# A change to a kernel

A Trainium2 kernel in Tile for eight cores. Each change is traced through the code before it is run; then its result is given, and at the end why.

## The inputs

From the reference program:

~~~python
D_MODEL = 1024
BATCH = 1
SEQ = 1024
DEPTH = 2
HEAD_DIM = 64
BLOCK = 128
WINDOW = 128
GRID_W = 64
A_HEADS = 6
A_KV_HEADS = 2
B_HEADS = 6
B_KV_HEADS = 2
C_HEADS = 6
C_V_DIM = 2 * HEAD_DIM
X_HEADS = 4
MEM_LEN = 256
REL_HEADS = 6
REL_BUCKETS = 32
REL_MAX_DIST = 128
ROPE_THETA = 10000.0
EPS = 1e-6
NEG_INF = -1e30
N_EVEN = (DEPTH + 1) // 2
N_ODD = DEPTH // 2
EVEN_MIX = (A_HEADS + B_HEADS + X_HEADS) * HEAD_DIM
ODD_MIX = C_HEADS * C_V_DIM + X_HEADS * HEAD_DIM
EVEN_SPLITS = (A_HEADS * HEAD_DIM, A_KV_HEADS * HEAD_DIM, A_KV_HEADS * HEAD_DIM,
               B_HEADS * HEAD_DIM, B_KV_HEADS * HEAD_DIM, B_KV_HEADS * HEAD_DIM,
               X_HEADS * HEAD_DIM, EVEN_MIX)
ODD_SPLITS = (C_HEADS * HEAD_DIM, C_HEADS * HEAD_DIM, C_HEADS * HEAD_DIM, C_HEADS * HEAD_DIM,
              C_HEADS * C_V_DIM, X_HEADS * HEAD_DIM, ODD_MIX)
EVEN_IN = sum(EVEN_SPLITS)
ODD_IN = sum(ODD_SPLITS)
kernel_name = "hybrid_window_axial_diff_encoder"
def setup_float32(seed: int = 0) -> dict:
    key = jax.random.key(0)
    ks = jax.random.split(key, 21)
    f32 = jnp.float32
    nrm = lambda k, shape, s: jax.random.normal(k, shape, f32) * s
    gain = lambda k, shape: 1.0 + 0.02 * jax.random.normal(k, shape, f32)
    dinv = D_MODEL ** -0.5
    return {
        "x": nrm(ks[0], (BATCH, SEQ, D_MODEL), 1.0),
        "mem": nrm(ks[1], (BATCH, MEM_LEN, D_MODEL), 1.0),
        "rel_bias": nrm(ks[2], (REL_BUCKETS, REL_HEADS), 0.5),
        "mem_norm": gain(ks[3], (D_MODEL,)),
        "final_norm": gain(ks[4], (D_MODEL,)),
        "even_norm": gain(ks[5], (N_EVEN, D_MODEL)),
        "even_w_in": nrm(ks[6], (N_EVEN, D_MODEL, EVEN_IN), dinv),
        "even_sink": nrm(ks[7], (N_EVEN, A_HEADS), 1.0),
        "even_q_norm": gain(ks[8], (N_EVEN, HEAD_DIM)),
        "even_k_norm": gain(ks[9], (N_EVEN, HEAD_DIM)),
        "even_w_mem_kv": nrm(ks[10], (N_EVEN, D_MODEL, 2 * X_HEADS * HEAD_DIM), dinv),
        "even_w_out": nrm(ks[11], (N_EVEN, EVEN_MIX, D_MODEL), EVEN_MIX ** -0.5),
        "odd_norm": gain(ks[12], (N_ODD, D_MODEL)),
        "odd_w_in": nrm(ks[13], (N_ODD, D_MODEL, ODD_IN), dinv),
        "odd_lambda_q1": nrm(ks[14], (N_ODD, HEAD_DIM), 0.1),
        "odd_lambda_k1": nrm(ks[15], (N_ODD, HEAD_DIM), 0.1),
        "odd_lambda_q2": nrm(ks[16], (N_ODD, HEAD_DIM), 0.1),
        "odd_lambda_k2": nrm(ks[17], (N_ODD, HEAD_DIM), 0.1),
        "odd_subln": gain(ks[18], (N_ODD, C_V_DIM)),
        "odd_w_mem_kv": nrm(ks[19], (N_ODD, D_MODEL, 2 * X_HEADS * HEAD_DIM), dinv),
        "odd_w_out": nrm(ks[20], (N_ODD, ODD_MIX, D_MODEL), ODD_MIX ** -0.5),
    }
def setup_float32(seed=0):
    import zlib
    import numpy as np
    out = dict(_drawn_inputs(seed))
    spreads = {}
    factors = {'mem_norm': 8.0,
     'final_norm': 23.778,
     'even_norm': 8.0,
     'even_sink': 8.0,
     'even_q_norm': 8.0,
     'even_k_norm': 8.0,
     'odd_norm': 4.071,
     'odd_lambda_q1': 200.0,
     'odd_subln': 200.0}
    for name, (base, spread) in spreads.items():
        noise = np.random.default_rng([zlib.crc32(name.encode()), seed]).standard_normal(out[name].shape)
        drawn = base * np.exp(spread * noise) if base else spread * noise
        out[name] = __import__('jax').numpy.asarray(drawn.astype(out[name].dtype))
    for name, factor in factors.items():
        out[name] = (out[name] * factor).astype(out[name].dtype)
    return out
def setup_inputs():
    return {k: jnp.asarray(v).astype(jnp.bfloat16) for k, v in setup_float32(0).items()}
~~~

## The kernel

This version passes the check below. Parts that the changes do not touch are left out, as marked.

~~~python
import math
from contextlib import ExitStack
import ml_dtypes
import numpy as np
import concourse.bass as bass
from concourse import mybir
from concourse.libnrt import PhysicalAddress, get_dma_mask_from_physical, logical_to_physical_core_id
F32 = mybir.dt.float32
BF16 = mybir.dt.bfloat16
F16 = mybir.dt.float16
ALU = mybir.AluOpType
ACTF = mybir.ActivationFunctionType
AX = mybir.AxisListType
PSUM = bass.MemoryType.PSUM
DRAM = bass.MemoryType.DRAM
NEG = -1e30
EPS = 1e-6
GROUPS = [list(range(8))]
LAM_INIT = 0.8 - 0.6 * math.exp(-0.3)
LINE = 2560
WL = 1664
def input_shard_spec():
    c8 = ("core_a", "core_b", "hbm")
    return {
        "x": (None, c8, None),
        "even_w_mem_kv": (None, None, c8),
        "odd_w_mem_kv": (None, None, c8),
    }
def _bucket(rel):
    n = np.abs(rel)
    nf = np.maximum(n, 1).astype(np.float32)
    large = 8 + (
        np.log(nf / np.float32(8)) / np.float32(math.log(16.0)) * np.float32(8)
    ).astype(np.int32)
    large = np.minimum(large, 15)
    return np.where(rel > 0, 16, 0) + np.where(n < 8, n, large)
def _onehot():
    m = np.zeros((33, LINE), np.float32)
    for x in range(2048):
        m[int(_bucket(np.array(1023 - x))), x] = 1.0
    for x in range(2048, 2560):
        rel = 255 - (x - 2048)
        row = int(_bucket(np.array(rel))) if abs(rel) <= 128 else 32
        m[row, x] = 1.0
    return m.astype(ml_dtypes.bfloat16)
def _rope():
    inv = 1.0 / (10000.0 ** (np.arange(0, 32, 2, dtype=np.float32) / 32))
    t = np.arange(1024)
    ang = np.concatenate(
        [(t // 64).astype(np.float32)[:, None] * inv, (t % 64).astype(np.float32)[:, None] * inv], -1
    )
    c, s = np.cos(ang).reshape(1024, 2, 1, 16), np.sin(ang).reshape(1024, 2, 1, 16)
    c = np.repeat(c, 2, axis=2).reshape(1024, 64)
    s = np.repeat(s, 2, axis=2).reshape(1024, 64)
    return np.concatenate([c, s], -1).astype(np.float32)
def chip_of(arm):
    rank = arm.logical % 8
    return rank, [
        PhysicalAddress.from_phys(logical_to_physical_core_id(arm.logical - rank + q, 0)) for q in range(8)
    ]
def kernel(tc, ins, outs):
    nc = tc.nc
    ET = mybir.EngineType
    with tc.manual_schedule(engines={ET.PE, ET.Activation, ET.DVE, ET.Pool, ET.SP}):
        _body(tc, nc, ins, outs[0])
def _body(tc, nc, ins, out):
    V, S, T, G = nc.vector, nc.scalar, nc.tensor, nc.gpsimd
    P = 128
    oh_d = nc.inline_tensor(_onehot(), "onehot_c")
# ... lines 70 to 75 left out
    vt_d = nc.inline_tensor(vt, "valid_c")
    with ExitStack() as es:
        cp = es.enter_context(tc.tile_pool(name="cp", bufs=1))
        wp = es.enter_context(tc.tile_pool(name="wp", bufs=2))
        ps_s = es.enter_context(tc.tile_pool(name="ps_s", bufs=2, space=PSUM))
        ps_t = es.enter_context(tc.tile_pool(name="ps_t", bufs=2, space=PSUM))
        ps_o = es.enter_context(tc.tile_pool(name="ps_o", bufs=2, space=PSUM))
        dp = es.enter_context(tc.tile_pool(name="dp", bufs=1, space=DRAM))
        def ctile(shape, dt, name, tag=None):
            return cp.tile(shape, dt, name=name, tag=tag or name)
        def s_tile(shape=(128, 1024)):
            return ps_s.tile(list(shape), F32, name="s", tag="s")
        def t_tile(shape, dt):
            return ps_t.tile(list(shape), dt, name="t", tag="t")
        def o_tile(n=512):
            return ps_o.tile([128, n], F32, name="o", tag="o")
        ld = nc.sync.dma_start
        win = ctile([128, 2, 384], F16, "win", "m5")
        ev = ctile([128, 8, 384], F16, "ev", "eva")
# ... lines 95 to 101 left out
        oh = ctile([33, WL], BF16, "oh", "m1")
        tab = ctile([33, 6], BF16, "tab")
        vtt = ctile([128, 2], F32, "vtt")
        sink = ctile([128, 6], BF16, "sink")
        w0kv = ctile([128, 8, 512], BF16, "w0kv", "t8")
        w0q = ctile([128, 8, 1024], BF16, "w0q", "wq")
        w0g = ctile([128, 8, 1024], BF16, "w0g", "wg")
        mb = ctile([128, 2, 1024], BF16, "mb", "m3")
        wm = ctile([128, 8, 128], BF16, "wm")
        w0d = ins["even_w_in"][0, :, :].rearrange("(k p) c -> p k c", p=128)
        w1d = ins["odd_w_in"][0, :, :].rearrange("(k p) c -> p k c", p=128)
        def ldw(dst, o, src, a, b, step):
            for k in range(0, 8, step):
                ld(out=dst[:, k:k + step, o:o + b - a], in_=src[:, k:k + step, a:b])
        def send(cc, sem, dst, src):
            inc = cc.remote_dma_broadcast_einops(dst, src, remote_sem=sem, repeat="R p f -> S p R f")
            cc.wait_inc(sem, inc, acquire=[dst])
        ld(out=xb[:], in_=ins["x"][0, :, :])
        V.memset(tab[:], NEG)
        warm = ctile([128, 512], F16, "warm", "q32")
        V.memset(warm[:], 0.0)
        S.dma_start(out=idb[:], in_=idb_d[:, :])
        S.dma_start(out=gn[0:8, :], in_=ins["even_norm"][0, :].rearrange("(k p) -> k p", p=128))
        S.dma_start(out=tab[0:32, :], in_=ins["rel_bias"][:, :])
        mhalf = ctile([128, 16], F32, "mhalf")
        G.memset(mhalf[:], -0.5)
        G.dma_start(out=gn[8:16, :], in_=ins["mem_norm"][:].rearrange("(k p) -> k p", p=128))
        G.dma_start(out=idh[:], in_=id_d[:, :])
        G.dma_start(out=gqk[:, 0, :], in_=ins["even_q_norm"][0:1, :].to_broadcast([128, 64]))
        G.dma_start(out=gqk[:, 1, :], in_=ins["even_k_norm"][0:1, :].to_broadcast([128, 64]))
        G.memset(win[:], 0.0)
        ones = ctile([128, 128], F16, "ones")
        G.memset(ones[:], 1.0)
        es0 = es.enter_context(ExitStack())
        cc0 = es0.enter_context(
            tc.collective(replica_groups=GROUPS, shared_outs=[win[:], ev[:], evm[:]], sems=3)
        )
        ld(out=oh[:, 1152:WL], in_=oh_d[:, 2048:LINE])
        ldw(w0kv, 0, w0d, 384, 640, 4)
        pid_s = nc.sync.partition_id()
        ld(out=rope[:].rearrange("p a b -> p (a b)"), in_=rope_d[bass.ds(pid_s * 128, 128), :])
        ldw(w0kv, 256, w0d, 1024, 1280, 4)
        ldw(w0q, 0, w0d, 0, 384, 4)
        ldw(w0q, 768, w0d, 1280, 1536, 4)
        wps = o_tile()
        def warm_pe(n, new=False):
            w = o_tile() if new else wps
            for _ in range(n):
                T.matmul(w[:], ones[:] if new else warm[:, 0:128], wo0[:, 0, 0:512] if new else warm[:], start=True, stop=True)
        def pow_mhalf(dst, src, w):
            G.tensor_tensor(dst, src, mhalf[:, 0:w], op=ALU.pow)
        def rsqrt_mean(dst, ss, n, w):
            V.tensor_scalar(dst, ss, 1.0 / n, EPS, op0=ALU.mult, op1=ALU.add)
            pow_mhalf(dst, dst, w)
        def sumsq(src, dst):
            junk = wp.tile([128, 1024], F16, name="junk", tag="e", bufs=4)
            S.activation(junk[:], src, ACTF.Square, accum_out=dst)
        def copy_out(eng, dst, src):
            if eng is S:
                S.activation(dst, src, ACTF.Copy)
            else:
                eng.tensor_copy(dst, src)
        warm_pe(4)
        ssx = ctile([128, 4], F32, "ssx")
        rx = ctile([128, 4], F32, "rx")
        rx8 = ctile([128, 2], F32, "rx8")
# ... lines 168 to 178 left out
        V.tensor_copy(xT[:], tp[:])
        V.tensor_scalar(rx[:, 0:1], ssx[:, 0:1], 1.0 / 1024, EPS, op0=ALU.mult, op1=ALU.add)
        pow_mhalf(rx[:, 0:1], rx[:, 0:1], 1)
        for k in range(8):
            if k % 3 == 2:
                G.tensor_scalar(hi0[:, k, :], xT[:, k, :], gT[:, k:k + 1], None, op0=ALU.mult)
            else:
                S.activation(hi0[:, k, :], xT[:, k, :], ACTF.Copy, scale=gT[:, k:k + 1])
        line_sb = ctile([6, WL], BF16, "line_sb", "m2")
        line_d = dp.tile([6, 1152], BF16, name="line_d")
        lineA_d = dp.tile([6, 512], BF16, name="lineA_d")
        def bias_line(a, b, n):
            lp = o_tile()
            T.matmul(lp[0:6, 0:b - a], tab[:], oh[:, a:b], start=True, stop=True)
            copy_out(V if n else S, line_sb[:, a:b], lp[0:6, 0:b - a])
            warm_pe(n)
        bias_line(1152, WL, 3)
        ld(out=lineA_d[:], in_=line_sb[:, 1152:WL])
        biasA = ctile([128, 6, 384], BF16, "biasA", "m6")
        lA_ap = lineA_d[:]
        ld(out=biasA[:], in_=bass.AP(lA_ap.tensor, lA_ap.offset, [[1, 128], [512, 6], [1, 384]]))
        ld(out=vtt[:], in_=vt_d[bass.ds(pid_s, 1), :].to_broadcast([128, 2]))
        ld(out=sink[:], in_=ins["even_sink"][0:1, :].to_broadcast([128, 6]))
        for k in range(8):
            V.scalar_tensor_tensor(
                lo0[:, k, :], xT[:, k, :], gT[:, k:k + 1], hi0[:, k, :], op0=ALU.mult, op1=ALU.subtract
            )
        V.tensor_scalar(rx8[:, 0:1], rx[:, 0:1], 0.125, None, op0=ALU.mult)
        V.tensor_scalar(rx8[:, 1:2], rx[:, 0:1], 0.5, None, op0=ALU.mult)
        rt = ctile([128, 2, 2, 64], F32, "rt")
        for qk in (1, 0):
            for cs in range(2):
                V.scalar_tensor_tensor(
                    rt[:, qk, cs, :], rope[:, cs, :], 0.125 if qk == 0 else 1.0, gqk[:, qk, :],
                    op0=ALU.mult, op1=ALU.mult,
                )
        payA = ctile([128, 384], F16, "payA")
        payB = ctile([128, 384], F16, "payB")
        paym = ctile([128, 384], F16, "paym")
        def proj_hi(ps, w, a, b, klo):
            for k in range(8):
                T.matmul(ps[:, 0:b - a], hi0[:, k, :], w[:, k, a:b], start=(k == 0), stop=(k == 7 and klo == 0))
        def proj_lo(ps, w, a, klo):
            for k in range(8):
                T.matmul(ps[:, 0:klo], lo0[:, k, :], w[:, k, a:a + klo], start=False, stop=(k == 7))
        def rope_combine(dst, t1, t2):
            d = dst.rearrange("p h (s t q) -> p (h s) t q", s=2, t=2)
            a = t1.rearrange("p h (s t q) -> p (h s) t q", s=2, t=2)
            b = t2.rearrange("p h (s t q) -> p (h s) t q", s=2, t=2)
            V.tensor_tensor(d[:, :, 0, :], a[:, :, 0, :], b[:, :, 1, :], op=ALU.subtract)
            V.tensor_tensor(d[:, :, 1, :], b[:, :, 0, :], a[:, :, 1, :], op=ALU.add)
        ka = s_tile((128, 512))
        kb = s_tile((128, 512))
        k32 = ctile([128, 2, 64], F32, "k32")
        bk32 = ctile([128, 2, 64], F32, "bk32")
        rk32 = ctile([128, 2, 64], F32, "rk32")
        ssk = ctile([128, 2], F32, "ssk")
        rsk = ctile([128, 2], F32, "rsk")
        kt = ctile([128, 2, 2, 64], F32, "kt")
        kst = ctile([128, 4, 2, 64], F16, "kst")
        def k_T(a, dst):
            tk = t_tile([128, 2, 128], F16)
            for i in range(2):
                T.transpose(tk[:, i, :], kst[:, a + i, :, :].rearrange("p a b -> p (a b)"), idh[:])
            V.tensor_copy(dst, tk[:].rearrange("p a b -> p (a b)"))
        proj_hi(ka, w0kv, 0, 256, 128)
        proj_lo(ka, w0kv, 0, 128)
        S.activation(k32[:], ka[:, 0:128], ACTF.Copy, scale=rx[:, 0:1])
        S.activation(payA[:, 256:384], ka[:, 128:256], ACTF.Copy, scale=rx[:, 0:1])
        V.tensor_copy(kst[:, 0:2, 0, :], k32[:])
        V.tensor_tensor(kst[:, 0:2, 1, :], k32[:], kst[:, 0:2, 0, :], op=ALU.subtract)
        proj_hi(kb, w0kv, 256, 512, 128)
        k_T(0, payA[:, 0:256])
        proj_lo(kb, w0kv, 256, 128)
        for arm in tc.SwitchCoreId([mybir.EngineType.Pool], n=128):
            rank, chip = chip_of(arm)
            arrive = 0
            for d in (-1, 1):
                if 0 <= rank + d < 8:
                    to = chip[rank + d]
                    cc0.remote_dma(
                        win[:, (1 - d) // 2, :], payA[:], remote_sem=cc0.sems[0],
                        pid=to.pnc, routing_id=to.rid,
                        dma_engine_mask=get_dma_mask_from_physical(chip[rank].phys, to.phys),
                    )
                    arrive += get_dma_mask_from_physical(to.phys, chip[rank].phys).bit_count()
            cc0.wait_inc(cc0.sems[0], arrive, acquire=[win[:]])
        V.tensor_copy(w0q[0:1, 0, 384:392], payA[0:1, 0:8])
        ldw(w0q, 384, w0d, 640, 1024, 4)
        S.activation(bk32[:], kb[:, 0:128], ACTF.Copy, scale=rx[:, 0:1])
        ksq = wp.tile([128, 1024], F32, name="ksq", tag="big", bufs=2)
        for h in range(2):
            S.activation(ksq[:, h * 64:h * 64 + 64], bk32[:, h, :], ACTF.Square, accum_out=ssk[:, h:h + 1])
        S.activation(payB[:, 256:384], kb[:, 128:256], ACTF.Copy, scale=rx[:, 0:1])
        for cs in range(2):
            V.tensor_tensor(
                kt[:, cs, :, :], bk32[:], rt[:, 1, cs:cs + 1, :].to_broadcast([128, 2, 64]), op=ALU.mult
            )
        rope_combine(rk32[:], kt[:, 0, :, :], kt[:, 1, :, :])
        rsqrt_mean(rsk[:], ssk[:], 64, 2)
        for h in range(2):
            V.tensor_scalar(kst[:, 2 + h, 0, :], rk32[:, h, :], rsk[:, h:h + 1], None, op0=ALU.mult)
            V.scalar_tensor_tensor(
                kst[:, 2 + h, 1, :], rk32[:, h, :], rsk[:, h:h + 1], kst[:, 2 + h, 0, :],
                op0=ALU.mult, op1=ALU.subtract,
            )
        qa = s_tile((128, 512))
        proj_hi(qa, w0q, 0, 384, 384)
        proj_lo(qa, w0q, 0, 384)
        q32 = ctile([128, 6, 64], F32, "q32", "q32")
        bq32 = ctile([128, 6, 64], F32, "bq32")
        S.activation(q32[:], qa[:, 0:384], ACTF.Copy, scale=rx8[:, 0:1])
        k_T(2, payB[:, 0:256])
        send(cc0, cc0.sems[1], ev[:], payB[:])
        V.tensor_copy(mb[0:1, 0, 0:8], payB[0:1, 0:8])
        for t in range(2):
            ld(out=mb[:, t, :], in_=ins["mem"][0, t * 128:(t + 1) * 128, :])
        ld(out=oh[:, 0:1152], in_=oh_d[:, bass.ds(pid_s * 128, 1152)])
        ldw(w0g, 0, w0d, 1536, 2560, 1)
        ld(out=wm[:, :, 0:64], in_=ins["even_w_mem_kv"][0, :, :].rearrange("(k p) c -> p k c", p=128))
        ld(out=wm[:, :, 64:128], in_=ins["odd_w_mem_kv"][0, :, :].rearrange("(k p) c -> p k c", p=128))
        wo0 = ctile([128, 8, 1024], BF16, "wo0", "wo")
        wo0d = ins["even_w_out"][0, :, :].rearrange("(k p) c -> p k c", p=128)
        ldw(wo0, 0, wo0d, 0, 1024, 1)
        w1kv = [ctile([128, 8, 384], BF16, f"w1kv{i}", f"evo{i}") for i in range(4)]
        for i in range(4):
            ldw(w1kv[i], 0, w1d, 768 + 384 * i, 1152 + 384 * i, 4)
        g1 = ctile([128, 1024], BF16, "g1", "gx")
        ld(out=g1[:], in_=ins["odd_norm"][0:1, :].to_broadcast([128, 1024]))
        lv = ctile([128, 4, 64], BF16, "lv")
        for i, n in enumerate(("odd_lambda_q1", "odd_lambda_k1", "odd_lambda_q2", "odd_lambda_k2")):
            ld(out=lv[:, i, :], in_=ins[n][0:1, :].to_broadcast([128, 64]))
        sub = ctile([128, 128], BF16, "sub")
        ld(out=sub[:], in_=ins["odd_subln"][0:1, :].to_broadcast([128, 128]))
        w1q = ctile([128, 8, 1024], BF16, "w1q", "wq")
        ldw(w1q, 0, w1d, 0, 768, 2)
        ldw(w1q, 768, w1d, 2304, 2560, 4)
        w1g = ctile([128, 8, 1024], BF16, "w1g", "wg")
        ldw(w1g, 0, w1d, 2560, 3584, 1)
        qT = ctile([128, 16, 2, 128], F16, "qT", "t8")
        def q_split(src, nh):
            qs = wp.tile([128, 6, 2, 2, 64], F16, name="qs", tag="qs", bufs=2)
            V.tensor_copy(qs[:, 0:nh, 0, 0, :], src)
            V.tensor_tensor(qs[:, 0:nh, 1, 0, :], src, qs[:, 0:nh, 0, 0, :], op=ALU.subtract)
            G.tensor_copy(qs[:, 0:nh, 0, 1, :], qs[:, 0:nh, 0, 0, :])
            G.tensor_copy(qs[:, 0:nh, 1, 1, :], qs[:, 0:nh, 1, 0, :])
            return qs
        def q_T(qs, a, n, h0, eng):
            tq = t_tile([128, n, 2, 128], F16)
            for j in range(n):
                for hl in range(2):
                    T.transpose(tq[:, j, hl, :], qs[:, a + j, hl, :, :].rearrange("p a b -> p (a b)"), idh[:])
            copy_out(eng, qT[:, h0:h0 + n, :, :], tq[:])
        qsA = q_split(q32[:], 6)
        V.tensor_scalar(biasA[:, :, 256:384], biasA[:, :, 256:384], vtt[:, 0:1], None, op0=ALU.add)
        V.tensor_scalar(biasA[:, :, 0:128], biasA[:, :, 0:128], vtt[:, 1:2], None, op0=ALU.add)
        qb = s_tile((128, 512))
        proj_hi(qb, w0q, 384, 768, 384)
        q_T(qsA, 0, 3, 0, S)
        q_T(qsA, 3, 3, 3, S)
        proj_lo(qb, w0q, 384, 384)
        S.activation(bq32[:], qb[:, 0:384], ACTF.Copy, scale=rx[:, 0:1])
        ssq = ctile([128, 6], F32, "ssq")
        rsq = ctile([128, 6], F32, "rsq")
        sqj = ctile([128, 6, 64], F32, "sqj")
        V.tensor_tensor(sqj[:], bq32[:], bq32[:], op=ALU.mult)
        V.tensor_reduce(ssq[:], sqj[:], axis=AX.X, op=ALU.add)
        rsqrt_mean(rsq[:], ssq[:], 64, 6)
        t1 = ctile([128, 6, 64], F32, "t1", "sqj")
        t2 = ctile([128, 6, 64], F32, "t2", "t2")
        bqr = ctile([128, 6, 64], F32, "bqr", "q32")
        mT = ctile([128, 8, 256], BF16, "mT", "m4")
        tms = [None, None]
        def mem_T(kk):
            tms[kk] = t_tile([128, 4, 256], BF16)
            for k in range(4):
                for t in range(2):
                    c = (kk * 4 + k) * 128
                    T.transpose(tms[kk][:, k, t * 128:(t + 1) * 128], mb[:, t, c:c + 128], idb[:])
        def mem_copy(kk):
            S.activation(mT[:, kk * 4:kk * 4 + 4, :], tms[kk][:], ACTF.Copy)
        nsink = ctile([128, 6], F32, "nsink")
        V.tensor_scalar(nsink[:], sink[:], -1.0, None, op0=ALU.mult)
        y0 = ctile([128, 1024], F16, "y0", "n3")
        def exp_rows(dst, src, nm, l, scale=1.0):
            S.activation(dst, src, ACTF.Exp, bias=nm, scale=scale, accum_out=l)
        def e_tile():
            return wp.tile([128, 1024], F16, name="e", tag="e", bufs=4)
        def et_tile():
            return wp.tile([128, 8, 128], F16, name="et", tag="et", bufs=3)
        def probs_T(e, nt, eng):
            tt = t_tile([128, 8, 128], F16)
            for t in range(nt):
                T.transpose(tt[:, t, :], e[:, t * 128:(t + 1) * 128], idh[:])
            et = et_tile()
            copy_out(eng, et[:, 0:nt, :], tt[:, 0:nt, :])
            return et
        def run_units(units, lag_t, lag_pv, after=()):
# ... lines 377 to 390 left out
        def nothing(st=None):
            return st
        def scale_gate(yt, o, r, sg, yc, nh):
            n = nh * 64
            tmp = wp.tile([128, 6, 64], F32, name="ftmp", tag="ftmp", bufs=1)
            V.tensor_tensor(
                tmp[:, 0:nh, :], o[:, 0:n].rearrange("p (h c) -> p h c", h=nh),
                r.unsqueeze(2).to_broadcast([128, nh, 64]), op=ALU.mult,
            )
            G.tensor_tensor(
                yt[:, yc:yc + n], tmp[:, 0:nh, :].rearrange("p h c -> p (h c)"), sg[:, yc:yc + n], op=ALU.mult
            )
        def gate_unit(hT, wf, rhalf, sg):
            def s():
# ... lines 405 to 411 left out
                th = wp.tile([128, 1024], F32, name="th", tag="big", bufs=2)
                S.activation(th[:], gps[:], ACTF.Tanh, scale=rhalf)
                zr = wp.tile([128, 1024], F32, name="zr", tag="big", bufs=2)
                S.activation(zr[:], gps[:], ACTF.Copy, scale=rhalf)
                return th, zr
            def stt(x):
                V.scalar_tensor_tensor(sg[:], x[0][:], 1.0, x[1][:], op0=ALU.add, op1=ALU.mult)
            return s, stt
        def cross_unit(qTf, mkTf, mvf, sg, yt, k=None):
            lx = wp.tile([128, 4], F32, name="xl", tag="xl")
            def s():
                xs = s_tile((128, 4, 256))
                for h in range(4):
                    terms = qTf(h)
                    for i, lh in enumerate(terms):
                        T.matmul(xs[:, h, :], lh, mkTf(h), start=(i == 0), stop=(i == len(terms) - 1))
                mx = wp.tile([128, 4], F32, name="xmx", tag="xmx")
                V.tensor_reduce(mx[:], xs[:], axis=AX.X, op=ALU.max, negate=True)
                return xs, mx
            def ex(x):
                xs, mx = x
                e = e_tile()
                for h in range(4):
                    exp_rows(e[:, h * 256:(h + 1) * 256], xs[:, h, :], mx[:, h:h + 1], lx[:, h:h + 1])
                return e
            def t(e):
                return probs_T(e, 8, S)
            def pv(et):
                o = o_tile()
                for h in range(4):
                    for t in range(2):
                        T.matmul(
                            o[:, h * 64:h * 64 + 64], et[:, h * 2 + t, :], mvf(h, t), start=(t == 0), stop=(t == 1)
                        )
                V.reciprocal(lx[:], lx[:])
                if k is not None:
                    V.tensor_scalar(lx[:], lx[:], k, None, op0=ALU.mult)
                scale_gate(yt, o, lx[:], sg, 768, 4)
# ... lines 450 to 455 left out
        def a_unit(hp):
            a = hp * 2
            def s():
                sp = s_tile((128, 2, 512))
                for j in range(2):
                    h = a + j
                    kv = h // 3
                    sj = sp[:, j, 0:384].rearrange("p (b c) -> p b c", b=3)
                    c = kv * 128
                    for hl in range(2):
                        T.matmul(
                            sj[:, 1, :], qT[:, h, hl, :], payA[:, c:c + 128], start=(hl == 0), stop=(hl == 1)
                        )
                    for hl in range(2):
                        T.matmul(
                            sj[:, 0::2, :], qT[:, h, hl, :], win[:, :, c:c + 128], start=(hl == 0), stop=(hl == 1)
                        )
                sa = wp.tile([128, 2, 384], F32, name="sa", tag="big", bufs=2)
                for j in range(2):
                    h = a + j
                    V.tensor_tensor_reduce(
                        sa[:, j, :], sp[:, j, 0:384], biasA[:, h, ::-1], -1.0, 3e38, ALU.add, ALU.min, nmA[:, h:h + 1]
                    )
                V.tensor_tensor(nmA[:, a:a + 2], nmA[:, a:a + 2], nsink[:, a:a + 2], op=ALU.min)
                return sa
            def ex(sa):
                e = e_tile()
                for j in range(2):
                    h = a + j
                    exp_rows(e[:, j * 384:(j + 1) * 384], sa[:, j, :], nmA[:, h:h + 1], lA[:, h:h + 1], scale=-1.0)
                return e
            def t(e):
                return probs_T(e, 6, V)
            def pv(et):
                if hp == 0:
                    oA[0] = o_tile()
                o = oA[0]
                for j in range(2):
                    h = a + j
                    kv = h // 3
                    c = 256 + kv * 64
                    for t, v in enumerate((win[:, 0, :], payA[:], win[:, 1, :])):
                        T.matmul(
                            o[:, h * 64:h * 64 + 64], et[:, j * 3 + t, :], v[:, c:c + 64],
                            start=(t == 0), stop=(t == 2),
                        )
            return s, ex, t, pv
# ... lines 503 to 507 left out
            def s():
                sp = s_tile()
                for j in range(2):
                    for hl in range(2):
                        T.matmul(
                            sp[:, j * 512:(j + 1) * 512], qT[:, 6 + h, hl, :],
                            ev[:, 4 * j:4 + 4 * j, kv * 128:128 + kv * 128],
                            start=(hl == 0), stop=(hl == 1),
                        )
                V.tensor_reduce(nmB[:, h:h + 1], sp[:], axis=AX.X, op=ALU.max, negate=True)
                return sp
            def ex(sp):
                e = e_tile()
                exp_rows(e[:], sp[:], nmB[:, h:h + 1], lB[:, h:h + 1])
                return e
            def t(e):
                return probs_T(e, 8, S if h in (1, 3) else V)
# ... lines 525 to 551 left out
        def mem_keys():
            G.tensor_copy(
                mk1n[:].rearrange("p t h c -> p h t c"),
                evm[:, 0:4, 256:384].rearrange("p h (t c) -> p h t c", t=2),
            )
            G.tensor_copy(mv1[:], evm[:, 4:8, 256:384])
            G.memset(qT1[:], 0.0)
            tmk = t_tile([128, 4, 256], F16)
            for h in range(4):
                for t in range(2):
                    T.transpose(tmk[:, h, t * 128:(t + 1) * 128], evm[:, h, t * 128:t * 128 + 128], idh[:])
            V.tensor_copy(mkT0[:], tmk[:])
        def mem_keys1():
            tmk1 = t_tile([128, 2, 256], F16)
            for pr in range(2):
                for t in range(2):
                    T.transpose(
                        tmk1[:, pr, t * 128:(t + 1) * 128],
                        mk1n[:, t, 2 * pr:2 * pr + 2, :].rearrange("p a b -> p (a b)"), idh[:],
                    )
            S.activation(mkT1[:], tmk1[:], ACTF.Copy)
# ... lines 573 to 575 left out
        def chunk_T(i, a, b, eng):
            dt, ident = (F16, idh) if i == 0 else (BF16, idb)
            ty = t_tile([128, b - a, 128], dt)
            for k in range(a, b):
                T.transpose(ty[:, k - a, :], ys[i][:, k * 128:(k + 1) * 128], ident[:])
            copy_out(eng, yTs[i][:, a:b, :], ty[:])
        pps = [None, None]
        def out_mm(i, wo, ks, js=(0, 1), start=False, stop=False):
            for j in js:
                if start:
                    pps[j] = s_tile((128, 512))
                for k in ks:
                    T.matmul(
                        pps[j][:], yTs[i][:, k, :], wo[:, k, j * 512:(j + 1) * 512],
                        start=(start and k == ks[0]), stop=(stop and k == ks[-1]),
                    )
# ... lines 592 to 595 left out
            sg0, y0,
        )
        au = [a_unit(h) for h in range(3)]
        ea0 = au[0][0]()
        V.tensor_tensor(t1[:], bq32[:], rt[:, 0, 0:1, :].to_broadcast([128, 6, 64]), op=ALU.mult)
        V.tensor_tensor(t2[:], bq32[:], rt[:, 0, 1:2, :].to_broadcast([128, 6, 64]), op=ALU.mult)
        rope_combine(bqr[:], t1[:], t2[:])
        xp = s_tile((128, 512))
        proj_hi(xp, w0q, 768, 1024, 256)
        proj_lo(xp, w0q, 768, 256)
        xq32 = ctile([128, 4, 64], F32, "xq32")
        S.activation(xq32[:], xp[:, 0:256], ACTF.Copy, scale=rx8[:, 0:1])
        mem_T(0)
        mem_copy(0)
        ea0 = au[0][1](ea0)
        V.tensor_tensor(bqr[:], bqr[:], rsq[:].unsqueeze(2).to_broadcast([128, 6, 64]), op=ALU.mult)
        qsB = q_split(bqr[:], 6)
        mem_T(1)
        mem_copy(1)
        ea1 = au[1][0]()
        ea1 = au[1][1](ea1)
        for t in range(2):
            sumsq(mb[:, t, :], ssx[:, 1 + t:2 + t])
        ta0 = au[0][2](ea0)
        q_T(qsB, 0, 3, 6, V)
        q_T(qsB, 3, 3, 9, V)
        ea2 = au[2][0]()
        ea2 = au[2][1](ea2)
        V.tensor_tensor(seA[:], nmA[:], nsink[:], op=ALU.subtract)
        S.activation(seA[:], seA[:], ACTF.Exp)
        rsqrt_mean(rx[:, 1:3], ssx[:, 1:3], 1024, 2)
        bias_line(0, 512, 0)
        bias_line(512, 1024, 0)
        ta1 = au[1][2](ea1)
        qsX = q_split(xq32[:], 4)
        hm = ctile([128, 2, 8, 256], F16, "hm", "t12")
        for k in range(8):
            S.activation(hm[:, 0, k, :], mT[:, k, :], ACTF.Copy, scale=gT[:, 8 + k:9 + k])
            V.scalar_tensor_tensor(
                hm[:, 1, k, :], mT[:, k, :], gT[:, 8 + k:9 + k], hm[:, 0, k, :], op0=ALU.mult, op1=ALU.subtract
# ... lines 636 to 641 left out
        ld(out=line_d[:], in_=line_sb[:, 0:1152])
# ... lines 643 to 685 left out
        def lam_a():
            for i in range(2):
                V.tensor_tensor(lprod[:, i, :], lv[:, 2 * i, :], lv[:, 2 * i + 1, :], op=ALU.mult)
            V.tensor_reduce(lsum[:], lprod[:], axis=AX.X, op=ALU.add)
            S.activation(lexp[:], lsum[:], ACTF.Exp)
# ... lines 691 to 703 left out
        def sm(i):
            st[i] = un[i][0]()
        def ex(i):
            st[i] = un[i][1](st[i])
        def tr(i):
            st[i] = un[i][2](st[i])
        def pv(i):
            un[i][3](st[i])
# ... lines 712 to 739 left out
        out_mm(0, wo0, [0, 1, 2, 3, 4], start=True)
# ... lines 741 to 744 left out
        out_mm(0, wo0, [5], stop=True)
# ... lines 746 to 760 left out
        def half(t, j):
            return t[:, j * 512:(j + 1) * 512]
        def add_sq(xout, xin, i, j):
            V.tensor_tensor(half(xout, j), pps[j][:], half(xin, j), op=ALU.add)
            junk = wp.tile([128, 1024], F16, name="junk", tag="e", bufs=4)
            S.activation(junk[:, 0:512], half(xout, j), ACTF.Square, accum_out=ss1[:, 2 * i + j:2 * i + j + 1])
        def x_rsqrt(i):
            V.tensor_tensor(ss1[:, 2 * i:2 * i + 1], ss1[:, 2 * i:2 * i + 1], ss1[:, 2 * i + 1:2 * i + 2], op=ALU.add)
            rsqrt_mean(r1[:, 2 * i:2 * i + 1], ss1[:, 2 * i:2 * i + 1], 1024, 1)
        add_sq(x1, xb, 0, 0)
        G.tensor_tensor(half(h1, 0), half(x1, 0), half(g1, 0), op=ALU.mult)
        add_sq(x1, xb, 0, 1)
        V.tensor_tensor(half(h1, 1), half(x1, 1), half(g1, 1), op=ALU.mult)
# ... lines 774 to 782 left out
        def proj1_T(ps, w, o, blocks):
            for i in blocks:
                for k in range(8):
                    T.matmul(
                        ps[:, i * 128:(i + 1) * 128], w[:, k, o + i * 128:o + (i + 1) * 128], hT1[:, k, :],
                        start=(k == 0), stop=(k == 7),
                    )
# ... lines 790 to 815 left out
        evo = [ctile([128, 8, 256], BF16, f"evo{i}", f"evo{i}") for i in range(4)]
# ... lines 817 to 819 left out
        ld(out=gf[:], in_=ins["final_norm"][:].unsqueeze(0).to_broadcast([128, 1024]))
# ... lines 821 to 840 left out
        def gate_half(j):
            gps = o_tile()
            for k in range(8):
                T.matmul(gps[:], hT1[:, k, :], w1g[:, k, j * 512:(j + 1) * 512], start=(k == 0), stop=(k == 7))
            S.activation(half(th1, j), gps[:], ACTF.Tanh, scale=r1[:, 1:2])
            return gps
        def gate_stt(j, gps):
            V.scalar_tensor_tensor(half(sg1, j), half(th1, j), 1.0, gps[:], op0=ALU.add, op1=ALU.mult)
            a, n = (0, 4) if j == 0 else (512, 2)
            s3 = sg1[:, a:a + n * 128].rearrange("p (h e) -> p h e", h=n)
            G.tensor_tensor(s3, s3, gsub[:].unsqueeze(1).to_broadcast([128, n, 128]), op=ALU.mult)
# ... lines 852 to 864 left out
        def c_unit(h):
            def s(i):
# ... lines 867 to 874 left out
                sb = wp.tile([128, 1024], F32, name="sb", tag="big", bufs=2)
# ... lines 876 to 879 left out
            def ex(x):
                e, sb, j12 = x
                exp_rows(e[:], sb[:], nmC[:, j12:j12 + 1], lC[:, j12:j12 + 1], scale=-1.0)
            def diag(es_):
                l1, l2 = lC[:, h:h + 1], lC[:, 6 + h:7 + h]
                E = V if h == 5 else G
                V.reciprocal(cC[:, h:h + 1], l2)
                E.tensor_tensor(cC[:, h:h + 1], cC[:, h:h + 1], l1, op=ALU.mult)
                d2 = wp.tile([128, 128], F16, name="d2", tag="d2")
                E.tensor_scalar(d2[:], idh[:], cC[:, h:h + 1], lam[:, 2:3], op0=ALU.mult, op1=ALU.mult)
                G.tensor_tensor(elC[:, h:h + 1], l1, l1, op=ALU.mult)
                G.tensor_scalar(elC[:, h:h + 1], elC[:, h:h + 1], lam[:, 3:4], None, op0=ALU.mult)
                return d2
            def t_half(es_, d2, et, half):
                tt = t_tile([128, 4, 128], F32)
                for t in range(4):
                    c = (half * 4 + t) * 128
                    T.matmul(tt[:, t, :], es_[0][0][:, c:c + 128], diag1[:], start=True, stop=False)
                    T.matmul(tt[:, t, :], es_[1][0][:, c:c + 128], d2[:], start=False, stop=True)
                copy_out(S if half == 0 else V, et[:, half * 4:half * 4 + 4, :], tt[:])
            def pv(et):
                oC[h] = o_tile(128)
                o = oC[h][:]
                for t in range(8):
                    T.matmul(
                        o, et[:, t, :], ev1v[:, t, h * 128:(h + 1) * 128], start=(t == 0), stop=(t == 7)
                    )
                sqj1 = wp.tile([128, 128], F32, name="sqj1", tag="sqj1")
                S.activation(sqj1[:], o, ACTF.Square, accum_out=ssC[:, h:h + 1])
            def fin():
                rv = rvC[:, h:h + 1]
                G.tensor_scalar(rv, ssC[:, h:h + 1], 1.0 / 128, elC[:, h:h + 1], op0=ALU.mult, op1=ALU.add)
                pow_mhalf(rv, rv, 1)
                G.tensor_tensor(rv, rv, r1[:, 1:2], op=ALU.mult)
            def fin_y():
                c = h * 128
                V.scalar_tensor_tensor(
                    y1[:, c:c + 128], oC[h][:], rvC[:, h:h + 1], sg1[:, c:c + 128],
                    op0=ALU.mult, op1=ALU.mult,
                )
# ... lines 920 to 978 left out
        V.tensor_tensor(half(xg, 1), half(x2, 1), half(gf, 1), op=ALU.mult)
        S.activation(fo[0][:], half(xg, 0), ACTF.Copy, scale=r1[:, 2:3])
        V.tensor_scalar(fo[1][:], half(xg, 1), r1[:, 2:3], None, op0=ALU.mult)
        for arm in tc.SwitchCoreId([mybir.EngineType.Pool, mybir.EngineType.SP], n=128):
# ... lines 983 to 995 left out
            if rank == 0:
                cc2.wait_entry_barrier(synchronizes=[e[:] for e in evo])
                for i in range(4):
                    cc2.wait_inc(cc2.sems[i], sum(m.bit_count() for m in masks[1:]), acquire=[evo[i][:]])
                    ld(
                        out=out[0, 128:1024, i * 256:(i + 1) * 256].rearrange("(r p) f -> p r f", p=128),
# ... lines 1002 to 1005 left out
~~~

## The check

Each version is built for the chip and then run in the instruction-level simulator with its race detector on. The run must end, and the outputs must be finite and agree with the reference within bounds. A version can fail by a data race, a semaphore race, a deadlock, NaN or inf, wrong values, a read of memory that it has not written, or a refusal by the build. The simulator fills memory that was never written with NaN and refuses most reads of bytes that still belong to an earlier tile. Tile gives a tile its slot at its first write; tiles of one tag take their slots in the order in which the code first writes them, while other ready work may be reordered; a deadlock over slots is found when the kernel is built. The race detector takes semaphore waits and drains, with what follows from them, as order. Queue order serves between TensorE's matmuls and transposes, except in the row-tile case below; on another engine it does not order a compute instruction's write after an earlier compute instruction's read, whatever the distance. It also counts as data races, when nothing orders them, two engines on one PSUM bank and 32-partition quadrant, reads included; two matmuls from different row tiles of one tiling mode into one bank and quadrant; and two Pool instructions in which different Q7 cores both read or both write the same 16 partitions, the cores being counted from each operand's start partition. A wait on an engine's compute instruction covers its earlier compute instructions. Most reads of SBUF or PSUM bytes last written under another tensor's name are refused, padding included.

## Change 1, to the kernel above

~~~diff
--- before.py
+++ after.py
@@ -140,9 +140,7 @@
         ldw(w0kv, 0, w0d, 384, 640, 4)
         pid_s = nc.sync.partition_id()
         ld(out=rope[:].rearrange("p a b -> p (a b)"), in_=rope_d[bass.ds(pid_s * 128, 128), :])
-        ldw(w0kv, 256, w0d, 1024, 1280, 4)
         ldw(w0q, 0, w0d, 0, 384, 4)
-        ldw(w0q, 768, w0d, 1280, 1536, 4)
         wps = o_tile()
         def warm_pe(n, new=False):
             w = o_tile() if new else wps
@@ -184,6 +182,7 @@
                 G.tensor_scalar(hi0[:, k, :], xT[:, k, :], gT[:, k:k + 1], None, op0=ALU.mult)
             else:
                 S.activation(hi0[:, k, :], xT[:, k, :], ACTF.Copy, scale=gT[:, k:k + 1])
+        biasA = ctile([128, 6, 384], BF16, "biasA", "m6")
         line_sb = ctile([6, WL], BF16, "line_sb", "m2")
         line_d = dp.tile([6, 1152], BF16, name="line_d")
         lineA_d = dp.tile([6, 512], BF16, name="lineA_d")
@@ -194,11 +193,8 @@
             warm_pe(n)
         bias_line(1152, WL, 3)
         ld(out=lineA_d[:], in_=line_sb[:, 1152:WL])
-        biasA = ctile([128, 6, 384], BF16, "biasA", "m6")
-        lA_ap = lineA_d[:]
-        ld(out=biasA[:], in_=bass.AP(lA_ap.tensor, lA_ap.offset, [[1, 128], [512, 6], [1, 384]]))
-        ld(out=vtt[:], in_=vt_d[bass.ds(pid_s, 1), :].to_broadcast([128, 2]))
-        ld(out=sink[:], in_=ins["even_sink"][0:1, :].to_broadcast([128, 6]))
+        ldw(w0kv, 256, w0d, 1024, 1280, 4)
+        ldw(w0q, 384, w0d, 640, 1024, 4)
         for k in range(8):
             V.scalar_tensor_tensor(
                 lo0[:, k, :], xT[:, k, :], gT[:, k:k + 1], hi0[:, k, :], op0=ALU.mult, op1=ALU.subtract
@@ -227,8 +223,6 @@
             b = t2.rearrange("p h (s t q) -> p (h s) t q", s=2, t=2)
             V.tensor_tensor(d[:, :, 0, :], a[:, :, 0, :], b[:, :, 1, :], op=ALU.subtract)
             V.tensor_tensor(d[:, :, 1, :], b[:, :, 0, :], a[:, :, 1, :], op=ALU.add)
-        ka = s_tile((128, 512))
-        kb = s_tile((128, 512))
         k32 = ctile([128, 2, 64], F32, "k32")
         bk32 = ctile([128, 2, 64], F32, "bk32")
         rk32 = ctile([128, 2, 64], F32, "rk32")
@@ -241,80 +235,6 @@
             for i in range(2):
                 T.transpose(tk[:, i, :], kst[:, a + i, :, :].rearrange("p a b -> p (a b)"), idh[:])
             V.tensor_copy(dst, tk[:].rearrange("p a b -> p (a b)"))
-        proj_hi(ka, w0kv, 0, 256, 128)
-        proj_lo(ka, w0kv, 0, 128)
-        S.activation(k32[:], ka[:, 0:128], ACTF.Copy, scale=rx[:, 0:1])
-        S.activation(payA[:, 256:384], ka[:, 128:256], ACTF.Copy, scale=rx[:, 0:1])
-        V.tensor_copy(kst[:, 0:2, 0, :], k32[:])
-        V.tensor_tensor(kst[:, 0:2, 1, :], k32[:], kst[:, 0:2, 0, :], op=ALU.subtract)
-        proj_hi(kb, w0kv, 256, 512, 128)
-        k_T(0, payA[:, 0:256])
-        proj_lo(kb, w0kv, 256, 128)
-        for arm in tc.SwitchCoreId([mybir.EngineType.Pool], n=128):
-            rank, chip = chip_of(arm)
-            arrive = 0
-            for d in (-1, 1):
-                if 0 <= rank + d < 8:
-                    to = chip[rank + d]
-                    cc0.remote_dma(
-                        win[:, (1 - d) // 2, :], payA[:], remote_sem=cc0.sems[0],
-                        pid=to.pnc, routing_id=to.rid,
-                        dma_engine_mask=get_dma_mask_from_physical(chip[rank].phys, to.phys),
-                    )
-                    arrive += get_dma_mask_from_physical(to.phys, chip[rank].phys).bit_count()
-            cc0.wait_inc(cc0.sems[0], arrive, acquire=[win[:]])
-        V.tensor_copy(w0q[0:1, 0, 384:392], payA[0:1, 0:8])
-        ldw(w0q, 384, w0d, 640, 1024, 4)
-        S.activation(bk32[:], kb[:, 0:128], ACTF.Copy, scale=rx[:, 0:1])
-        ksq = wp.tile([128, 1024], F32, name="ksq", tag="big", bufs=2)
-        for h in range(2):
-            S.activation(ksq[:, h * 64:h * 64 + 64], bk32[:, h, :], ACTF.Square, accum_out=ssk[:, h:h + 1])
-        S.activation(payB[:, 256:384], kb[:, 128:256], ACTF.Copy, scale=rx[:, 0:1])
-        for cs in range(2):
-            V.tensor_tensor(
-                kt[:, cs, :, :], bk32[:], rt[:, 1, cs:cs + 1, :].to_broadcast([128, 2, 64]), op=ALU.mult
-            )
-        rope_combine(rk32[:], kt[:, 0, :, :], kt[:, 1, :, :])
-        rsqrt_mean(rsk[:], ssk[:], 64, 2)
-        for h in range(2):
-            V.tensor_scalar(kst[:, 2 + h, 0, :], rk32[:, h, :], rsk[:, h:h + 1], None, op0=ALU.mult)
-            V.scalar_tensor_tensor(
-                kst[:, 2 + h, 1, :], rk32[:, h, :], rsk[:, h:h + 1], kst[:, 2 + h, 0, :],
-                op0=ALU.mult, op1=ALU.subtract,
-            )
-        qa = s_tile((128, 512))
-        proj_hi(qa, w0q, 0, 384, 384)
-        proj_lo(qa, w0q, 0, 384)
-        q32 = ctile([128, 6, 64], F32, "q32", "q32")
-        bq32 = ctile([128, 6, 64], F32, "bq32")
-        S.activation(q32[:], qa[:, 0:384], ACTF.Copy, scale=rx8[:, 0:1])
-        k_T(2, payB[:, 0:256])
-        send(cc0, cc0.sems[1], ev[:], payB[:])
-        V.tensor_copy(mb[0:1, 0, 0:8], payB[0:1, 0:8])
-        for t in range(2):
-            ld(out=mb[:, t, :], in_=ins["mem"][0, t * 128:(t + 1) * 128, :])
-        ld(out=oh[:, 0:1152], in_=oh_d[:, bass.ds(pid_s * 128, 1152)])
-        ldw(w0g, 0, w0d, 1536, 2560, 1)
-        ld(out=wm[:, :, 0:64], in_=ins["even_w_mem_kv"][0, :, :].rearrange("(k p) c -> p k c", p=128))
-        ld(out=wm[:, :, 64:128], in_=ins["odd_w_mem_kv"][0, :, :].rearrange("(k p) c -> p k c", p=128))
-        wo0 = ctile([128, 8, 1024], BF16, "wo0", "wo")
-        wo0d = ins["even_w_out"][0, :, :].rearrange("(k p) c -> p k c", p=128)
-        ldw(wo0, 0, wo0d, 0, 1024, 1)
-        w1kv = [ctile([128, 8, 384], BF16, f"w1kv{i}", f"evo{i}") for i in range(4)]
-        for i in range(4):
-            ldw(w1kv[i], 0, w1d, 768 + 384 * i, 1152 + 384 * i, 4)
-        g1 = ctile([128, 1024], BF16, "g1", "gx")
-        ld(out=g1[:], in_=ins["odd_norm"][0:1, :].to_broadcast([128, 1024]))
-        lv = ctile([128, 4, 64], BF16, "lv")
-        for i, n in enumerate(("odd_lambda_q1", "odd_lambda_k1", "odd_lambda_q2", "odd_lambda_k2")):
-            ld(out=lv[:, i, :], in_=ins[n][0:1, :].to_broadcast([128, 64]))
-        sub = ctile([128, 128], BF16, "sub")
-        ld(out=sub[:], in_=ins["odd_subln"][0:1, :].to_broadcast([128, 128]))
-        w1q = ctile([128, 8, 1024], BF16, "w1q", "wq")
-        ldw(w1q, 0, w1d, 0, 768, 2)
-        ldw(w1q, 768, w1d, 2304, 2560, 4)
-        w1g = ctile([128, 8, 1024], BF16, "w1g", "wg")
-        ldw(w1g, 0, w1d, 2560, 3584, 1)
         qT = ctile([128, 16, 2, 128], F16, "qT", "t8")
         def q_split(src, nh):
             qs = wp.tile([128, 6, 2, 2, 64], F16, name="qs", tag="qs", bufs=2)
@@ -329,24 +249,6 @@
                 for hl in range(2):
                     T.transpose(tq[:, j, hl, :], qs[:, a + j, hl, :, :].rearrange("p a b -> p (a b)"), idh[:])
             copy_out(eng, qT[:, h0:h0 + n, :, :], tq[:])
-        qsA = q_split(q32[:], 6)
-        V.tensor_scalar(biasA[:, :, 256:384], biasA[:, :, 256:384], vtt[:, 0:1], None, op0=ALU.add)
-        V.tensor_scalar(biasA[:, :, 0:128], biasA[:, :, 0:128], vtt[:, 1:2], None, op0=ALU.add)
-        qb = s_tile((128, 512))
-        proj_hi(qb, w0q, 384, 768, 384)
-        q_T(qsA, 0, 3, 0, S)
-        q_T(qsA, 3, 3, 3, S)
-        proj_lo(qb, w0q, 384, 384)
-        S.activation(bq32[:], qb[:, 0:384], ACTF.Copy, scale=rx[:, 0:1])
-        ssq = ctile([128, 6], F32, "ssq")
-        rsq = ctile([128, 6], F32, "rsq")
-        sqj = ctile([128, 6, 64], F32, "sqj")
-        V.tensor_tensor(sqj[:], bq32[:], bq32[:], op=ALU.mult)
-        V.tensor_reduce(ssq[:], sqj[:], axis=AX.X, op=ALU.add)
-        rsqrt_mean(rsq[:], ssq[:], 64, 6)
-        t1 = ctile([128, 6, 64], F32, "t1", "sqj")
-        t2 = ctile([128, 6, 64], F32, "t2", "t2")
-        bqr = ctile([128, 6, 64], F32, "bqr", "q32")
         mT = ctile([128, 8, 256], BF16, "mT", "m4")
         tms = [None, None]
         def mem_T(kk):
@@ -596,7 +498,111 @@
             sg0, y0,
         )
         au = [a_unit(h) for h in range(3)]
+        ka = s_tile((128, 512))
+        qa = s_tile((128, 512))
+        proj_hi(ka, w0kv, 0, 256, 128)
+        proj_lo(ka, w0kv, 0, 128)
+        S.activation(k32[:], ka[:, 0:128], ACTF.Copy, scale=rx[:, 0:1])
+        S.activation(payA[:, 256:384], ka[:, 128:256], ACTF.Copy, scale=rx[:, 0:1])
+        V.tensor_copy(kst[:, 0:2, 0, :], k32[:])
+        V.tensor_tensor(kst[:, 0:2, 1, :], k32[:], kst[:, 0:2, 0, :], op=ALU.subtract)
+        proj_hi(qa, w0q, 0, 384, 384)
+        k_T(0, payA[:, 0:256])
+        proj_lo(qa, w0q, 0, 384)
+        for arm in tc.SwitchCoreId([mybir.EngineType.Pool], n=128):
+            rank, chip = chip_of(arm)
+            arrive = 0
+            for d in (-1, 1):
+                if 0 <= rank + d < 8:
+                    to = chip[rank + d]
+                    cc0.remote_dma(
+                        win[:, (1 - d) // 2, :], payA[:], remote_sem=cc0.sems[0],
+                        pid=to.pnc, routing_id=to.rid,
+                        dma_engine_mask=get_dma_mask_from_physical(chip[rank].phys, to.phys),
+                    )
+                    arrive += get_dma_mask_from_physical(to.phys, chip[rank].phys).bit_count()
+            cc0.wait_inc(cc0.sems[0], arrive, acquire=[win[:]])
+        V.tensor_copy(biasA[0:1, 0, 0:8], payA[0:1, 0:8])
+        lA_ap = lineA_d[:]
+        ld(out=biasA[:], in_=bass.AP(lA_ap.tensor, lA_ap.offset, [[1, 128], [512, 6], [1, 384]]))
+        ld(out=vtt[:], in_=vt_d[bass.ds(pid_s, 1), :].to_broadcast([128, 2]))
+        ld(out=sink[:], in_=ins["even_sink"][0:1, :].to_broadcast([128, 6]))
+        ldw(w0q, 768, w0d, 1280, 1536, 4)
+        for t in range(2):
+            ld(out=mb[:, t, :], in_=ins["mem"][0, t * 128:(t + 1) * 128, :])
+        ld(out=oh[:, 0:1152], in_=oh_d[:, bass.ds(pid_s * 128, 1152)])
+        for k in range(2):
+            ld(out=w0g[:, k, :], in_=w0d[:, k, 1536:2560])
+        q32 = ctile([128, 6, 64], F32, "q32", "q32")
+        bq32 = ctile([128, 6, 64], F32, "bq32")
+        S.activation(q32[:], qa[:, 0:384], ACTF.Copy, scale=rx8[:, 0:1])
+        qsA = q_split(q32[:], 6)
+        V.tensor_scalar(biasA[:, :, 256:384], biasA[:, :, 256:384], vtt[:, 0:1], None, op0=ALU.add)
+        V.tensor_scalar(biasA[:, :, 0:128], biasA[:, :, 0:128], vtt[:, 1:2], None, op0=ALU.add)
+        kb = s_tile((128, 512))
+        proj_hi(kb, w0kv, 256, 512, 128)
+        q_T(qsA, 0, 3, 0, S)
+        q_T(qsA, 3, 3, 3, S)
+        proj_lo(kb, w0kv, 256, 128)
+        S.activation(bk32[:], kb[:, 0:128], ACTF.Copy, scale=rx[:, 0:1])
+        ksq = wp.tile([128, 1024], F32, name="ksq", tag="big", bufs=2)
+        for h in range(2):
+            S.activation(ksq[:, h * 64:h * 64 + 64], bk32[:, h, :], ACTF.Square, accum_out=ssk[:, h:h + 1])
+        S.activation(payB[:, 256:384], kb[:, 128:256], ACTF.Copy, scale=rx[:, 0:1])
+        for cs in range(2):
+            V.tensor_tensor(
+                kt[:, cs, :, :], bk32[:], rt[:, 1, cs:cs + 1, :].to_broadcast([128, 2, 64]), op=ALU.mult
+            )
+        rope_combine(rk32[:], kt[:, 0, :, :], kt[:, 1, :, :])
+        rsqrt_mean(rsk[:], ssk[:], 64, 2)
         ea0 = au[0][0]()
+        for h in range(2):
+            V.tensor_scalar(kst[:, 2 + h, 0, :], rk32[:, h, :], rsk[:, h:h + 1], None, op0=ALU.mult)
+            V.scalar_tensor_tensor(
+                kst[:, 2 + h, 1, :], rk32[:, h, :], rsk[:, h:h + 1], kst[:, 2 + h, 0, :],
+                op0=ALU.mult, op1=ALU.subtract,
+            )
+        ea0 = au[0][1](ea0)
+        qb = s_tile((128, 512))
+        proj_hi(qb, w0q, 384, 768, 384)
+        k_T(2, payB[:, 0:256])
+        send(cc0, cc0.sems[1], ev[:], payB[:])
+        proj_lo(qb, w0q, 384, 384)
+        S.activation(bq32[:], qb[:, 0:384], ACTF.Copy, scale=rx[:, 0:1])
+        V.tensor_copy(w0g[0:1, 2, 0:8], payB[0:1, 0:8])
+        for k in range(2, 8):
+            ld(out=w0g[:, k, :], in_=w0d[:, k, 1536:2560])
+        ld(out=wm[:, :, 0:64], in_=ins["even_w_mem_kv"][0, :, :].rearrange("(k p) c -> p k c", p=128))
+        ld(out=wm[:, :, 64:128], in_=ins["odd_w_mem_kv"][0, :, :].rearrange("(k p) c -> p k c", p=128))
+        wo0 = ctile([128, 8, 1024], BF16, "wo0", "wo")
+        wo0d = ins["even_w_out"][0, :, :].rearrange("(k p) c -> p k c", p=128)
+        ldw(wo0, 0, wo0d, 0, 1024, 1)
+        w1kv = [ctile([128, 8, 384], BF16, f"w1kv{i}", f"evo{i}") for i in range(4)]
+        for i in range(4):
+            ldw(w1kv[i], 0, w1d, 768 + 384 * i, 1152 + 384 * i, 4)
+        g1 = ctile([128, 1024], BF16, "g1", "gx")
+        ld(out=g1[:], in_=ins["odd_norm"][0:1, :].to_broadcast([128, 1024]))
+        lv = ctile([128, 4, 64], BF16, "lv")
+        for i, n in enumerate(("odd_lambda_q1", "odd_lambda_k1", "odd_lambda_q2", "odd_lambda_k2")):
+            ld(out=lv[:, i, :], in_=ins[n][0:1, :].to_broadcast([128, 64]))
+        sub = ctile([128, 128], BF16, "sub")
+        ld(out=sub[:], in_=ins["odd_subln"][0:1, :].to_broadcast([128, 128]))
+        w1q = ctile([128, 8, 1024], BF16, "w1q", "wq")
+        ldw(w1q, 0, w1d, 0, 768, 2)
+        ldw(w1q, 768, w1d, 2304, 2560, 4)
+        w1g = ctile([128, 8, 1024], BF16, "w1g", "wg")
+        ldw(w1g, 0, w1d, 2560, 3584, 1)
+        ea1 = au[1][0]()
+        ssq = ctile([128, 6], F32, "ssq")
+        rsq = ctile([128, 6], F32, "rsq")
+        sqj = ctile([128, 6, 64], F32, "sqj")
+        V.tensor_tensor(sqj[:], bq32[:], bq32[:], op=ALU.mult)
+        V.tensor_reduce(ssq[:], sqj[:], axis=AX.X, op=ALU.add)
+        rsqrt_mean(rsq[:], ssq[:], 64, 6)
+        ea1 = au[1][1](ea1)
+        t1 = ctile([128, 6, 64], F32, "t1", "sqj")
+        t2 = ctile([128, 6, 64], F32, "t2", "t2")
+        bqr = ctile([128, 6, 64], F32, "bqr", "q32")
         V.tensor_tensor(t1[:], bq32[:], rt[:, 0, 0:1, :].to_broadcast([128, 6, 64]), op=ALU.mult)
         V.tensor_tensor(t2[:], bq32[:], rt[:, 0, 1:2, :].to_broadcast([128, 6, 64]), op=ALU.mult)
         rope_combine(bqr[:], t1[:], t2[:])
@@ -605,15 +611,12 @@
         proj_lo(xp, w0q, 768, 256)
         xq32 = ctile([128, 4, 64], F32, "xq32")
         S.activation(xq32[:], xp[:, 0:256], ACTF.Copy, scale=rx8[:, 0:1])
+        V.tensor_tensor(bqr[:], bqr[:], rsq[:].unsqueeze(2).to_broadcast([128, 6, 64]), op=ALU.mult)
+        qsB = q_split(bqr[:], 6)
         mem_T(0)
         mem_copy(0)
-        ea0 = au[0][1](ea0)
-        V.tensor_tensor(bqr[:], bqr[:], rsq[:].unsqueeze(2).to_broadcast([128, 6, 64]), op=ALU.mult)
-        qsB = q_split(bqr[:], 6)
         mem_T(1)
         mem_copy(1)
-        ea1 = au[1][0]()
-        ea1 = au[1][1](ea1)
         for t in range(2):
             sumsq(mb[:, t, :], ssx[:, 1 + t:2 + t])
         ta0 = au[0][2](ea0)
~~~

### Trace

1. Hunks in order.
 - Hunk 1: drops two early loads, `w0kv` 256:512 and `w0q` 768:1024.
 - Hunk 2: `biasA` (tag m6) gets its `tile()` call before `line_sb`.
 - Hunk 3: the loads of `biasA`, `vtt` and `sink` leave this place; `w0kv` 256:512 and `w0q` 384:768 are loaded here.
 - Hunk 4: `ka` and `kb` (tag s) leave.
 - Hunk 5: the K projections, window exchange, `send`, `qa`, and the later weight loads leave.
 - Hunk 6: `qsA`, the `biasA` adds, `qb`, `ssq`, `rsq`, `sqj`, `t1`, `t2` and `bqr` leave.
 - Hunk 7: all of these come back after `au = [...]`, interleaved with units 0 and 1, with new gating copies into `biasA[0:1, 0, 0:8]` and `w0g[0:1, 2, 0:8]`.
 - Hunk 8: `ea0` exp and the `ea1` calls leave their old places; the `bqr` scaling and `qsB` move ahead of `mem_T(0)`.

2. Do the s slots still cycle? Two slots of 4 KiB, two banks each. First writes: `ka` slot 0, `qa` slot 1, `kb` slot 0, unit 0's `sp` slot 1, `qb` slot 0, unit 1's `sp` slot 1, `xp` slot 0, unit 2's `sp` slot 1. `kb` needs the reads into `k32` and `payA[:, 256:384]`, both coded before it. Unit 0's `sp` needs `q32`'s activation, earlier. `qb` needs the reads into `bk32` and `payB[:, 256:384]`, earlier. Unit 1 needs unit 0's `tensor_tensor_reduce`, inside `s()`. `xp` needs `bq32`'s activation. No cycle in this run.

3. Tag big has two slots: `ksq`, `sa` of unit 0, `sa` of unit 1 (over `ksq`), `sa` of unit 2 (over unit 0's, read by `au[0][1](ea0)` beforehand). Tag e: in the printed code `e0`, `e1`, two `junk`, then `e2`; `e2` takes `e0`'s slot after `ta0 = au[0][2](ea0)`, which is coded earlier. Closed.

4. Does each projection find its weights? `proj_hi(qa, w0q, 0, 384, 384)` uses the kept load of 0:384. `kb` uses `w0kv` 256:512, loaded in hunk 3. `qb` uses `w0q` 384:768, likewise. `xp` uses 768:1024, loaded after the `biasA` load and before `xp`. `w1q` shares tag wq with `w0q`, so its load waits for `xp`'s matmuls; everything `xp` needs is queued on SP ahead of `w1q`. No cycle there.

5. Are the gating copies legal? `V.tensor_copy(biasA[0:1, 0, 0:8], payA[0:1, 0:8])` is F16 to BF16, SBUF to SBUF on VectorE, and the later `ld(out=biasA[:], ...)` overwrites it all. `w0g[0:1, 2, 0:8]` is overwritten by the k = 2 load. The values put there do not survive.

6. Tags q32 and sqj: `bqr` is first written by `rope_combine` after `q_split(q32[:], 6)` has read `q32`; `t1` follows the reduce of `sqj`. Both fit.

7. The moved loads of small constants: who reads them, and where? `vtt` is read by the two `V.tensor_scalar(biasA...)` lines, which moved along and stand after the load. `biasA` is read by unit 0 after both.

8. `sink`: the load is now `ld(out=sink[:], in_=ins["even_sink"][0:1, :].to_broadcast([128, 6]))`, after `au = [a_unit(h) for h in range(3)]`. Its reader is `V.tensor_scalar(nsink[:], sink[:], -1.0, None, op0=ALU.mult)`, printed after `mem_copy` and before `y0`. Was that reader moved? Hunk 6 ends at the head of `mem_T`, and hunk 7 begins at `sg0, y0,` with `au` following. The `nsink` line lies between them and is untouched, as plain code in `_body`, not inside a function.

9. So the new order is: `nsink` reads all six columns of `sink` on 128 partitions, and only later does SP write `sink`. The printed code has no other write: `sink` has its own tag with one buffer, and the old early load is deleted. Dependencies come from code order, so the later load becomes a write after this read and cannot feed it. Slots come at the first write, so at the read `sink` has not had one.

10. Could it be harmless? `nsink` feeds `V.tensor_tensor(nmA..., nsink..., op=ALU.min)` and `seA`, which is exponentiated, so it is used. The read itself is of bytes no instruction has written under that name; the NaN fill would be the content otherwise. This holds on every schedule.

11. The rest: `wo0`, `g1`, `lv`, `sub` and `w1kv` are now bound later; the printed readers sit in functions called later or in code after them. Lines 573 to 575 and 592 to 595 are left out and are not judged. `mb` is loaded before `mem_T(0)`; `oh[:, 0:1152]` before `bias_line(0, 512, 0)`.

12. Weighing: slots, weights and gating copies trace clean. One fault is certain: `nsink` is computed from `sink` ahead of its only printed load. The forecast is a refused read of never-written memory, met before any NaN could reach an output.

Verdict before the run: it reads memory that it has not written, or goes out of bounds (chance of passing: 4 in 100).

### Result

The version read memory that it had not written, or went out of bounds.

~~~text
concourse.bass_interp.WorkerFailure: Worker process crashed during simulation: 1 (exit code 1), 2 (exit code 1), 3 (exit code 1), 4 (exit code 1), 5 (exit code 1), 6 (exit code 1), 7 (exit code 1), 8 (exit code 1)
Worker 1 raised RuntimeError: Attempt to read data for sbuf tensor sink_125 (id: 18) accessed memory that's uninitialized
(The other workers' errors are in this exception's `raised`, and on stderr.)
~~~

## Trying a fix

Steps 8 and 9 found this: `sink_125` is the `sink` that the `nsink` line reads on all 8 workers before its moved load. The repair moves that reader behind the load, beside the `vtt` readers, so the later load order stays. No other printed reader was left behind.

~~~diff
--- before.py
+++ after.py
@@ -261,5 +261,4 @@
             S.activation(mT[:, kk * 4:kk * 4 + 4, :], tms[kk][:], ACTF.Copy)
         nsink = ctile([128, 6], F32, "nsink")
-        V.tensor_scalar(nsink[:], sink[:], -1.0, None, op0=ALU.mult)
         y0 = ctile([128, 1024], F16, "y0", "n3")
         def exp_rows(dst, src, nm, l, scale=1.0):
@@ -540,4 +539,5 @@
         V.tensor_scalar(biasA[:, :, 256:384], biasA[:, :, 256:384], vtt[:, 0:1], None, op0=ALU.add)
         V.tensor_scalar(biasA[:, :, 0:128], biasA[:, :, 0:128], vtt[:, 1:2], None, op0=ALU.add)
+        V.tensor_scalar(nsink[:], sink[:], -1.0, None, op0=ALU.mult)
         kb = s_tile((128, 512))
         proj_hi(kb, w0kv, 256, 512, 128)
~~~

`nsink` now reads `sink` after its load and before unit 0's `min`. Both tiles keep their own tags, so no space changes. The VectorE wait adds no cycle: the SP loads ahead of `sink` need only the `biasA` copy, coded earlier. `qT` reuses `w0kv`'s slot with `proj_lo(kb, ...)` coded later, but PE reaches it with both t slots taken and needs no third. A left-out early reader or a hidden race remains the main risk. Chance of passing: 85 in 100.

The patched version passed the check.

The run confirms the cure and, with it, the moved loads and exchange as they stand together; the patched version was not run on a chip. It adds only the order the data needs and gives up no part of the change. Loading `sink` earlier would also mend it. One wording needs correction. "need only the `biasA` copy": `ld(out=lineA_d[:], ...)`, also ahead of `sink`, needs the copy into `line_sb`.

## Why change 1 failed

The deciding rule is the check's: a VectorE read of SBUF bytes that the version has not written is refused. Before the change, the load's place ahead of the reader protected it. The fault would reach a chip too, though none was run: the code would make `nsink` from whatever bytes lie in that SBUF space, and `nsink` enters `nmA` by `ALU.min` and `seA`, which is exponentiated.

The trace in hindsight. Steps 8 and 9 decided it, and they hold. Recounted, the s sequence in step 2 alternates two slots as stated, and the big sequence in step 3 holds. The trace did not follow tag t8: `qT` takes `w0kv`'s slot, and its first write is coded before `proj_lo(kb, w0kv, 256, 128)`. The two `q_T` calls fill the two t slots and that projection needs none, so TensorE goes on and frees `w0kv`. Step 11 left unprinted lines unjudged. The patched version differs from the failing one only by the place of the `nsink` computation, and it passes with the moved exchange, loads and projections.

To carry over. When a change moves a load later in a long body, find every reader of that tile and check that each still stands after it, including one-line preparations such as a negation that the diff does not touch.
